# A change to a kernel

A Trainium2 kernel in raw Bass. Each change is traced through the code before it is run; then its result is given, and at the end why.

## The inputs

From the reference program:

~~~python
D_MODEL = 1024
BATCH = 1
SEQ = 512
DEPTH = 2
DEC_BATCH = 8
DEC_SEQ = 16
PAST_LEN = 256
CHUNK = 64
Q_BLOCK = 128
N_A = DEPTH // 2
N_B = DEPTH - N_A
SB_HEADS = 16
SB_HEAD_DIM = D_MODEL // SB_HEADS
SB_WIDTH = SB_HEADS * SB_HEAD_DIM
DA_HEADS = 8
DA_HEAD_DIM = D_MODEL // (2 * DA_HEADS)
DA_V_DIM = 2 * DA_HEAD_DIM
DA_WIDTH = DA_HEADS * DA_V_DIM
DA_QK_WIDTH = DA_HEADS * 2 * DA_HEAD_DIM
ROT_DIM = DA_HEAD_DIM // 4
ROPE_THETA = 500000.0
NORM_EPS = 1e-6
MASK_VALUE = -1e30
kernel_name = "yoco_stickbreak_diffattn_stream_step"
_drawn_inputs = setup_inputs
def setup_inputs(seed: int = 0) -> dict:
    key = jax.random.key(seed)
    ks = jax.random.split(key, 32)
    f32 = jnp.float32
    D = D_MODEL
    sd = D ** -0.5
    def nrm(k, shape, s=1.0):
        return jax.random.normal(k, shape, f32) * s
    def gain(k, shape):
        return 1.0 + 0.05 * jax.random.normal(k, shape, f32)
    return {
        "x_prompt": nrm(ks[0], (BATCH, SEQ, D)),
        "x_sample": nrm(ks[1], (DEC_BATCH, DEC_SEQ, D)),
        "c_prompt": nrm(ks[2], (BATCH, D)),
        "c_sample": nrm(ks[3], (DEC_BATCH, D)),
        "cache_a_k": nrm(ks[4], (N_A, DEC_BATCH, PAST_LEN, SB_HEADS, SB_HEAD_DIM)),
        "cache_a_v": nrm(ks[5], (N_A, DEC_BATCH, PAST_LEN, SB_HEADS, SB_HEAD_DIM)),
        "cache_b_k": nrm(ks[6], (DEC_BATCH, PAST_LEN, DA_HEADS, 2, DA_HEAD_DIM)),
        "cache_b_v": nrm(ks[7], (DEC_BATCH, PAST_LEN, DA_HEADS, DA_V_DIM)),
        "ln_pre_a": gain(ks[8], (N_A, D)),
        "ln_post_a": gain(ks[9], (N_A, D)),
        "mod_w_a": nrm(ks[10], (N_A, D, 3 * D), sd),
        "mod_b_a": nrm(ks[11], (N_A, 3 * D), 0.02),
        "w_in_a": nrm(ks[12], (N_A, D, 4 * SB_WIDTH), sd),
        "w_out_a": nrm(ks[13], (N_A, SB_WIDTH, D), SB_WIDTH ** -0.5),
        "ln_kv": gain(ks[14], (D,)),
        "mod_w_kv": nrm(ks[15], (D, 2 * D), sd),
        "mod_b_kv": nrm(ks[16], (2 * D,), 0.02),
        "w_kv_b": nrm(ks[17], (D, DA_QK_WIDTH + DA_WIDTH), sd),
        "ln_pre_b": gain(ks[18], (N_B, D)),
        "ln_post_b": gain(ks[19], (N_B, D)),
        "mod_w_b": nrm(ks[20], (N_B, D, 3 * D), sd),
        "mod_b_b": nrm(ks[21], (N_B, 3 * D), 0.02),
        "w_in_b": nrm(ks[22], (N_B, D, DA_QK_WIDTH + DA_WIDTH), sd),
        "w_out_b": nrm(ks[23], (N_B, DA_WIDTH, D), DA_WIDTH ** -0.5),
        "lambda_q1": nrm(ks[24], (N_B, DA_HEAD_DIM), 0.1),
        "lambda_k1": nrm(ks[25], (N_B, DA_HEAD_DIM), 0.1),
        "lambda_q2": nrm(ks[26], (N_B, DA_HEAD_DIM), 0.1),
        "lambda_k2": nrm(ks[27], (N_B, DA_HEAD_DIM), 0.1),
        "subln_b": gain(ks[28], (N_B, DA_V_DIM)),
    }
def setup_inputs(seed=0):
    import zlib
    import numpy as np
    out = dict(_drawn_inputs(seed))
    spreads = {}
    factors = {'mod_b_kv': 2.701, 'lambda_q1': 5.746, 'lambda_k1': 8.0}
    for name, (base, spread) in spreads.items():
        noise = np.random.default_rng([zlib.crc32(name.encode()), seed]).standard_normal(out[name].shape)
        drawn = base * np.exp(spread * noise) if base else spread * noise
        out[name] = __import__('jax').numpy.asarray(drawn.astype(out[name].dtype))
    for name, factor in factors.items():
        out[name] = (out[name] * factor).astype(out[name].dtype)
    return out
~~~

## The kernel

This version passes the check below. Parts that the changes do not touch are left out, as marked.

~~~python
import math
from contextlib import ExitStack
import numpy as np
import concourse.bass as bass
from concourse import mybir
from concourse.alu_op_type import AluOpType as ALU
F32 = mybir.dt.float32
BF16 = mybir.dt.bfloat16
F32R = mybir.dt.float32r
ACT = mybir.ActivationFunctionType
AX = mybir.AxisListType
P = 128
D = 1024
KT = D // P
SEQ = 512
NT = SEQ // P
NSEQ = 8
NEW = 16
TT = NT + 1
TOK = TT * P
PAST = 256
PK = PAST // P
KEYS = PAST + NEW
PAIRS = 8
HD = 64
NC = 512
ROWS = 1 + NSEQ
# ... lines 28 to 65 left out
def build(nc, i, o):
    ctx = ExitStack()
    with ctx:
# ... lines 69 to 78 left out
        X, RA, RB, RC, RD, KN = (region(20) for _ in range(6))
        WR, RH = region(16), region(5)
        def tok(r):
            return r.rearrange("p (t n) -> p t n", t=TT)
        def feat(r):
            return r.rearrange("p (k n) -> p k n", k=KT)
# ... lines 85 to 89 left out
        hhl = sb("h_parts", [P, 2, KT, TOK], F32R)
        whl = sb("w_parts", [P, 2, 2, 2 * NC], F32R)
        hhi, hlo = hhl[:, 0], hhl[:, 1]
        x = tok(X)
        wraw = [sub(WR, 4 * b, 2 * NC) for b in range(2)]
        mraw = [cut(WR, 8 + 4 * b, k=2, n=NC) for b in range(2)]
        G = [sb(f"gate_{l}", [P, 2, D]) for l in "ab"]
        modT = sb("modT", [P, 6, KT, ROWS])
        const = sb("const", [P, C_N])
        ident = const[:, C_ID:C_ID + P]
        maskf = cut(WR, 12, n=3 * P + NEW)
        maskb = sb("maskb", [P, 2 * P + NEW + P], BF16)
        mask_sb, mask_da = maskb[:, 0:P], maskb[:, P:2 * P]
        mask_new, identb = maskb[:, 2 * P:2 * P + NEW], maskb[:, 2 * P + NEW:]
        lnT = sb("lnT", [P, 3, KT])
        biasT = sb("biasT", [P, 6, KT])
# ... lines 106 to 114 left out
        first = [cut(r, 0, k=KT, n=NC) for r in (RA, RB, RC, RD)]
        cT, cin = cut(RH, 0, k=KT, r=32), cut(RH, 1, k=KT, r=ROWS)
        lamv = cut(RH, 1.5, a=4, d=HD)
        gvec = [[sub(X, 8 * l + 4 * b, D) for b in range(2)] for l in range(2)]
        def msum(m):
            return sub(RH, 3, NC) if m % 2 == 0 else sub(RC, 16, NC) if m < 4 else sub(X, 16, NC)
# ... lines 121 to 125 left out
        junk = [sub(RH, 2 * b, NC) for b in range(2)]
        qz = cut(WR, 8, b=2, h=2, n=NC)
        AT = cut(KN, 0, h=2, j=NT, q=NC)
        vst = cut(KN, 16, b=2, j=NT, n=P)
        beta, stay, ex = cut(X, 0, b=4, n=NC), cut(X, 8, b=4, n=NC), cut(X, 16, b=2, n=NC)
        pr, wT = cut(KN, 0, b=2, c=2, n=NC), cut(KN, 8, b=2, n=NC)
# ... lines 132 to 149 left out
        ps = [ctx.enter_context(nc.psum_tensor(f"bank{b}", [P, NC], F32)) for b in range(8)]
# ... lines 151 to 173 left out
        def piece(w, c, s):
            return w.rearrange("(k p) n -> p k n", p=P)[:, 2 * s:2 * s + 2, NC * c:NC * (c + 1)]
# ... lines 176 to 182 left out
        A0, YA, B0, YB = 0, 6, 8, 14
        dst_of = {"ak": knat, "av": v, "aq": qnat, "bk": kbn, "bv": vb, "bq": qbn}
        freed, count = {}, {"act": 0, "dve": 0}
        for ci, (kind, _, _) in enumerate(chunks):
            for t in range(TT):
                engines = ("act", "dve") if kind[0] == "y" else (("act", "dve")[t % 2],)
                freed[ci, t] = []
                for e in engines:
                    count[e] += 1
# ... lines 192 to 198 stand in the diff
            task_end.append(len(tasks))
# ... lines 200 to 206 stand in the diff
        s_maskb, s_silu_c, s_cz, s_lam, s_lamx, s_sub = (sem(n) for n in (
            "masks_cast", "silu_c", "c_zeroed", "lambda_dots", "lambda_exp", "subln_scaled"))
        s_gb, s_first = sem("gate_vectors_in"), [sem(f"first_in{n}") for n in range(4)]
        s_w, s_mw = [sem(f"weights_in{b}") for b in range(2)], [sem(f"mod_weights_in{b}") for b in range(2)]
        s_whi, s_wlo, s_wu = sem("w_high"), sem("w_low"), sem("w_slot_used")
        s_mu, s_macc, s_msum, s_mout, s_mdone = (sem(n) for n in (
            "mod_slot_used", "mod_first_summed", "mod_partial_read", "mod_out", "mod_read"))
        s_dve = sem("dve_chain")
# ... lines 215 to 219 left out
        s_hhi, s_hlo, s_hhs, s_hls = sem("h_high"), sem("h_low"), sem("h_high_samples"), sem("h_low_samples")
# ... lines 221 to 227 left out
        s_ghi, s_glo, s_g, s_gr = ([sem(f"g_{n}_{l}") for l in "ab"] for n in ("w_high", "w_low", "projected", "read"))
# ... lines 229 to 253 left out
        def wait_chunk_read(eng, ci):
            for t in (TT - 2, TT - 1):
                wait_read(eng, ci, t)
# ... lines 257 to 263 stand in the diff
        for st, groups, banks in STAGES:
            tr_of[st] = []
            for g, grp in enumerate(groups):
                affine = st in ("xa", "xb")
                engines = ["dve"] if (affine and grp[0] == "s") or st == "og" else ["act", "dve"] if st == "xb" \
                    else [("act", "dve")[g % 2]]
                tr_of[st].append((len(uses), grp))
                uses.append((engines, banks[g % len(banks)]))
        def tr_done(n, e):
            return sum(e in u for u, _ in uses[:n + 1])
        def wait_tr_read(eng, n):
            for e in uses[n][0]:
                eng.wait_ge({"act": s_trA, "dve": s_trV}[e], tr_done(n, e))
        def wait_group_read(eng, st, grp):
            wait_tr_read(eng, next(n for n, g in tr_of[st] if g == grp))
        def wait_stage_read(eng, st):
            n = tr_of[st][-1][0]
# ... lines 281 to 284 left out
            kind, k = grp
            return dst[:, k, 0:SEQ] if kind == "p" else dst[:, 4 * k:4 * k + 4, SEQ:TOK]
        def tr_bank(n, grp):
# ... lines 288 to 295 stand in the diff
        for idx in range(len(ALL)):
            beside.setdefault((A0 + 2, idx + 1) if idx < 7 else (A0 + 3, idx - 6), []).append(("ka", idx))
            beside.setdefault((YB - 2, idx // 2), []).append(("kb", idx))
        for idx in range(len(HALVES[0])):
            beside.setdefault((YA - 1, idx + 1), []).append(("q1a", idx))
            beside.setdefault((YB - 1, idx + 3), []).append(("q1b", idx))
        H_BASE = {"xa": 0, "ya": KT, "kv": 2 * KT, "b": 3 * KT, "yb": 4 * KT}
        h_src = {"xa": h32a, "ya": feat(RB), "kv": hkv32, "b": hb32, "yb": gT}
        def split_ready(eng, name, k):
            if name in ("xa", "kv"):
                st = "xa" if name == "xa" else "xb"
                wait_group_read(eng, st, ("p", k))
                wait_group_read(eng, st, ("s", k // 4))
            elif name == "ya":
                eng.wait_ge(s_gate, k + 1)
            elif name == "b":
                wait_slot_used(eng, SL * 11 + k // 2)
            else:
# ... lines 314 to 321 stand in the diff
        block = ctx.enter_context(nc.Block())
        @block.sync
        def _(sp):
            sp.dma_start(cin, i["cT"]).then_inc(s_c, 16)
            sp.dma_start(const[:, :], i["consts"]).then_inc(s_const, 16)
            sp.dma_start(first[0], i["mod_w_a"][0].rearrange("(k p) n -> p k n", p=P)[:, :, 0:NC]).then_inc(s_first[0], 16)
            sp.dma_start(x[:, 0:NT, :], i["x_prompt"].rearrange("b (t p) n -> p (b t) n", p=P)).then_inc(s_x, 16)
            sp.dma_start(x[:, NT, :], i["x_sample"].rearrange("s q n -> (s q) n")).then_inc(s_x, 16)
            sp.dma_start(maskf, i["masks"]).then_inc(s_mask, 16)
            sp.dma_start(lnT[:, :, :], i["lnT"]).then_inc(s_vec, 16)
# ... lines 332 to 348 stand in the diff
                sp.dma_start(gvec[l][0], bias[0, 2 * D:3 * D].partition_broadcast(P)).then_inc(s_gb, 16)
                sp.dma_start(gvec[l][1], ln[0].partition_broadcast(P)).then_inc(s_gb, 16)
            sp.wait_ge(s_maskb, 1)
            for n in range(SL * YA):
# ... lines 353 to 355 left out
                for b in range(2):
                    m = order[4 + 2 * ci + b]
                    sp.dma_start(mraw[b], piece(mods[m][1], mods[m][2], s)).then_inc(s_mw[b], 16)
                if 2 <= n + 2 < SL * YA:
                    load(n + 2)
            def gates(l, slots):
                def one(p, b):
                    sp.dma_start(wraw[b].rearrange("p (k n) -> p k n", k=KT), gcols[l][:, :, bass.ts(p, P)]).then_inc(s_gw[l][b], 16)
# ... lines 364 to 370 left out
            gates(0, SL * YA)
# ... lines 372 to 382 left out
            load(SL * YA)
            load(SL * YA + 1)
# ... lines 385 to 397 left out
            for n in range(SL * YA + 2, SL * B0 + 2):
# ... lines 399 to 415 left out
            def load_caches(first, b, out, key=True):
                s = first + b
# ... lines 418 to 424 left out
                if out:
                    rows_out(first + (b - 2), b)
# ... lines 427 to 442 left out
            sp.wait_ge(s_tr, tr_of["og"][-1][0] + 1)
# ... lines 444 to 453 left out
        def _(pool):
# ... lines 455 to 465 left out
            def stage_q(p, b, src, done, scores, per):
                pool.wait_ge(scores, p * per + (HEAD - per))
                for h in range(2):
                    rows = slice(HD * h, HD * (h + 1))
# ... lines 470 to 481 left out
            pool.wait_ge(s_mu, SL * YA)
# ... lines 483 to 485 left out
            wait_stage_read(pool, "q1a")
# ... lines 487 to 499 left out
            def residual(layer):
                pool.wait_ge(s_xr, 32 + 16 * layer)
                for t in range(TT):
                    pool.wait_ge(s_ys, layer * TT + t + 1)
                    nc.gpsimd.tensor_tensor(x[:, t, 0:NC], x[:, t, 0:NC], ysb[:, t, 0:NC], ALU.add).then_inc(s_x2p, 1)
# ... lines 505 to 526 left out
        def _(act):
# ... lines 528 to 531 left out
            nc.scalar.activation(cT[:, :, 0:ROWS], cin, ACT.Silu).then_inc(s_silu_c, 1)
            act.wait_ge(s_lam, 1)
            nc.scalar.activation(small[:, 2:4], small[:, 0:2], ACT.Exp).then_inc(s_lamx, 1)
            def square_sums(stage, dst, ready):
                for t in range(TT):
                    ready(t)
                    nc.scalar.activation(dst[:, t, :], x[:, t, :], ACT.Square,
                                         accum_out=ss[:, TT * stage + t:TT * stage + t + 1]).then_inc(s_ss, 1)
                act.wait_ge(s_var, stage + 1)
                nc.scalar.activation(ss[:, TT * stage:TT * (stage + 1)], ss[:, TT * stage:TT * (stage + 1)],
                                     ACT.Sqrt).then_inc(s_sqrt, 1)
                act.wait_ge(s_rstd, stage + 1)
                for t in NORM_ACT:
                    nc.scalar.activation(dst[:, t, :], x[:, t, :], ACT.Copy, scale=rstd[:, TT * stage + t:TT * stage + t + 1])\
                        .then_inc(s_xhA, 1)
            def w_high(n):
                if n >= SL * len(chunks):
                    return
                act.wait_ge(s_w[n % 2], 16 * (n // 2 + 1))
                if n >= 2:
                    wait_slot_used(act, n - 2)
                nc.scalar.activation(whl[:, n % 2, 0, :], wraw[n % 2], ACT.Copy).then_inc(s_whi, 1)
            def h_high(name, k):
                split_ready(act, name, k)
                n = h_columns(name)
                nc.scalar.activation(hhi[:, k, n], h_src[name][:, k, n], ACT.Copy).then_inc(s_hhi, 1)
# ... lines 558 to 560 left out
            def y_scale(layer, t):
                act.wait_ge(s_yr, layer * TT + t + 1)
                act.wait_ge(s_pjV, freed[(YA, YB)[layer], t][1][1])
                nc.scalar.activation(ysb[:, t, 0:NC], ysb[:, t, 0:NC], ACT.Copy, scale=yvar[:, 0, t:t + 1]).then_inc(s_ys, 1)
            def read(ci):
                kind, c = chunks[ci][0], chunks[ci][2]
                for t in range(TT):
                    for e, v_ in freed[ci, t]:
# ... lines 569 to 579 left out
                        else:
                            nc.scalar.activation(dst_of[kind][:, t, NC * (c % 2):NC * (c % 2 + 1)], ps[t][:, :],
                                                 ACT.Copy).then_inc(s_pjA, 1)
            def read_group(stage, idx, dst):
                n, grp = tr_of[stage][idx]
# ... lines 585 to 587 left out
            def stream(c0, c1, split=1, ahead=0):
                for n in range(SL * c0, SL * c1):
                    if SL * c0 + split <= n + 1 < SL * c1 + ahead:
                        w_high(n + 1)
                    for stage, idx in beside_slot(n):
                        read_group(stage, idx, tr_out[stage])
                    if n % SL == SL - 1:
                        read(n // SL)
                    if n // SL == 11:
                        for k in range(2 * (n % SL), 2 * (n % SL) + 2):
                            h_high("b", k)
            def affine(dst, k, bank, vs):
                nc.scalar.activation(dst, bank, ACT.Identity, bias=modT[:, vs, k, 0:1], scale=modT[:, vs + 1, k, 0:1])\
                    .then_inc(s_trA, 1)
            act.wait_ge(s_x, 32)
# ... lines 603 to 619 stand in the diff
            def g_high(l, p, b):
                act.wait_ge(s_gw[l][b], (p - b) * 8 + 16)
                act.wait_ge(s_g[l], p * 2 + (HEAD - 2))
# ... lines 623 to 626 left out
            wait_stage_read(act, "q2a")
            wait_chunk_read(act, 5)
            act.wait_ge(s_mdone, len(tasks))
# ... lines 630 to 695 left out
            w_high(SL * YA)
            act.wait_ge(s_gr[0], HEAD + 2 * PAIRS)
            for k in range(KT):
                nc.scalar.activation(gT[:, k, :], gT[:, k, :], ACT.Silu).then_inc(s_gact, 1)
                if k >= 1:
                    h_high("ya", k - 1)
            h_high("ya", KT - 1)
            stream(YA, B0, ahead=1)
# ... lines 704 to 707 left out
            w_high(SL * B0 + 1)
            modulate("xb", "kv", hkv32, 2)
            act.wait_ge(s_xs, 16 * TT)
            stream(B0, YB, 2)
# ... lines 712 to 729 left out
            def pair_b(p, b, more):
                for u in range(NT):
                    if u < NT - 1:
                        exps(p, u + 1)
                    elif more:
# ... lines 735 to 745 left out
            for idx in range(len(HALVES[1])):
# ... lines 747 to 764 left out
            def sample_b(s, b, more, tile=None, silus=()):
# ... lines 766 to 775 left out
                if tile is not None:
# ... lines 777 to 791 left out
            head_root(slice(0, NT * PAIRS), 1)
            act.wait_ge(s_gr[1], HEAD + 2 * PAIRS)
            w_high(SL * YB)
            sample_b(NSEQ - 1, 1, False, silus=(0, 1))
            silu(2)
            w_high(SL * YB + 1)
            silu(3)
            h_high("yb", 0)
            silu(4)
            h_high("yb", 1)
            for k in (5, 6, 7):
                silu(k)
            h_high("yb", 2)
            act.wait_ge(s_oin, 16)
            squares(NT)
            h_high("yb", 3)
            h_high("yb", 4)
            head_root(slice(NT * PAIRS, TT * PAIRS), 2)
            for k in (5, 6, 7):
                h_high("yb", k)
            for j in range(2):
                wait_group_read(act, "og", ("s", j))
                part = (slice(None), slice(4 * j, 4 * j + 4), slice(SEQ, TOK))
                nc.scalar.activation(hhi[part], gT[part], ACT.Copy).then_inc(s_hhs, 1)
            stream(YB, len(chunks), 2)
# ... lines 817 to 820 left out
        def _(dve):
# ... lines 822 to 829 left out
            nc.vector.memset(cT[:, :, ROWS:32], 0.0).then_inc(s_cz, 1)
            def norm(stage, dst):
                a, b = TT * stage, TT * (stage + 1)
                dve.wait_ge(s_ss, b)
                nc.vector.tensor_scalar(ss[:, a:b], ss[:, a:b], 1.0 / D, EPS, ALU.mult, ALU.add).then_inc(s_var, 1)
                dve.wait_ge(s_sqrt, stage + 1)
                nc.vector.reciprocal(rstd[:, a:b], ss[:, a:b]).then_inc(s_rstd, 1)
                dve.wait_ge(s_rstd, stage + 1)
# ... lines 838 to 840 left out
            def read_partial(m):
                if m >= 2:
                    dve.wait_ge(s_mout, task_end[m - 2 if m < 6 else 2 * m - 7])
                if m < 4:
# ... lines 845 to 851 stand in the diff
                dve.wait_ge(s_mout, n + 1)
                if c < 4:
                    vi = {"a": 0, "kv": 2, "b": 4}[group] + c // 2
                    k = slice(4 * (c % 2), 4 * (c % 2) + 4)
                    dst = modT[:, vi, k, :]
                    bias = biasT[:, vi, k].unsqueeze(2).to_broadcast([P, 4, ROWS])
                    src = mod_bank(n)[:, 0:4 * ROWS].rearrange("p (k r) -> p k r", k=4)
                    if vi % 2 == 0:
                        nc.vector.tensor_tensor(dst, src, bias, ALU.add).then_inc(s_mdone, 1)
                    else:
                        link(nc.vector.tensor_tensor(dst, src, bias, ALU.add))
                        ln = lnT[:, vi // 2, k].unsqueeze(2).to_broadcast([P, 4, ROWS])
                        link(nc.vector.tensor_scalar(dst, dst, 1.0, None, ALU.add))
                        nc.vector.tensor_tensor(dst, dst, ln, ALU.mult).then_inc(s_mdone, 1)
                else:
                    layer = 0 if group == "a" else 1
                    half = slice(NC * (c - 4), NC * (c - 3))
                    dve.wait_ge(s_gb, 64)
                    dst = G[layer][:, r, half]
                    link(nc.vector.tensor_tensor(dst, ps[7][:, :], gvec[layer][0][:, half], ALU.add))
                    nc.vector.tensor_tensor(dst, dst, gvec[layer][1][:, half], ALU.mult).then_inc(s_mdone, 1)
            def w_low(n):
                if n >= SL * len(chunks):
                    return
                dve.wait_ge(s_whi, n + 1)
                nc.vector.tensor_tensor(whl[:, n % 2, 1, :], wraw[n % 2], whl[:, n % 2, 0, :].bitcast(F32), ALU.subtract)\
                    .then_inc(s_wlo, 1)
            def h_low(name, k):
                dve.wait_ge(s_hhi, H_BASE[name] + k + 1)
                n = h_columns(name)
                nc.vector.tensor_tensor(hlo[:, k, n], h_src[name][:, k, n], hhi[:, k, n].bitcast(F32), ALU.subtract)\
                    .then_inc(s_hlo, 1)
# ... lines 884 to 886 left out
            def residual(layer, t):
# ... lines 888 to 891 left out
                dve.wait_ge(s_pjV, freed[(YA, YB)[layer] + 1, t][1][1])
                nc.vector.scalar_tensor_tensor(x[:, t, NC:D], ysb[:, t, NC:D], yvar[:, 0, t:t + 1], x[:, t, NC:D],
                                               ALU.mult, ALU.add).then_inc(s_x2, 1)
            def read(ci):
                kind, c = chunks[ci][0], chunks[ci][2]
                for t in range(TT):
                    for e, v_ in freed[ci, t]:
# ... lines 899 to 901 left out
                        if kind[0] == "y":
                            dst = ysb[:, t, NC * c:NC * (c + 1)]
                            dve.wait_ge(s_pjA, freed[ci, t][0][1])
                        else:
                            dst = dst_of[kind][:, t, NC * (c % 2):NC * (c % 2 + 1)]
                        if kind[0] == "y" and c == 1:
                            y_variance(int(ci >= YB), t)
                        if kind[0] == "y":
                            gate = G[int(ci >= YB)][:, int(t == NT), NC * c:NC * (c + 1)]
# ... lines 911 to 915 left out
            def read_group(stage, idx, dst):
                n, grp = tr_of[stage][idx]
# ... lines 918 to 920 left out
            def stream(c0, c1, split=1, ahead=0):
                for n in range(SL * c0, SL * c1):
                    ci, s = divmod(n, SL)
                    if SL * c0 + split <= n + 1 < SL * c1 + ahead:
                        w_low(n + 1)
                    if n == SL * (YB - 1):
                        wait_chunk_read(dve, YB - 2)
                        rotate(qbn, gate0, 0, PAIRS)
                    for stage, idx in beside_slot(n):
                        read_group(stage, idx, tr_out[stage])
                    todo = tasks_of(ci - 1) if ci < YA else []
                    if s < len(todo):
                        finish_task(todo[s])
                    if s == SL - 1:
                        if ci < YA:
                            read_partial(4 + ci)
                        read(ci)
                    if ci == 11:
                        h_low("b", 2 * s)
                        h_low("b", 2 * s + 1)
                    if n == SL * 10 - 1:
                        wait_chunk_read(dve, 9)
                        rotate(kbn, gate0, 0, 2 * PAIRS)
# ... lines 944 to 951 left out
                                                const[:, C_M0:C_M0 + 1], ALU.mult, ALU.add))
            link(nc.vector.tensor_scalar(subs[:, :], subs[:, :], 1.0 - LAMBDA_INIT, None, ALU.mult))
            read_partial(0)
# ... lines 955 to 968 stand in the diff
                src = ps[uses[n][1]][:, :].rearrange("p (k s q) -> p k s q", k=4, q=NEW)
                sc, sh = (modT[:, vs + a, k, 1:ROWS].unsqueeze(3).to_broadcast([P, 4, NSEQ, NEW]) for a in (1, 0))
                link(nc.vector.tensor_tensor(d, src, sc, ALU.mult))
                return nc.vector.tensor_tensor(d, d, sh, ALU.add)
            def prompt_affine(dst, n, k, vs):
                return nc.vector.tensor_scalar(dst[:, k, 0:SEQ], ps[uses[n][1]][:, :], modT[:, vs + 1, k, 0:1],
                                               modT[:, vs, k, 0:1], ALU.mult, ALU.add)
            for idx, (n, (kind, k)) in enumerate(tr_of["xa"]):
# ... lines 977 to 987 stand in the diff
                x1, x2 = h4[:, :, :, 0:HALF], h4[:, :, :, HALF:ROT]
                cs, sn = (const[:, c_:c_ + TT * HALF].rearrange("p (t d) -> p t d", t=TT).unsqueeze(2)
# ... lines 990 to 993 left out
                nc.vector.tensor_tensor(tm[1], x2, sn, ALU.mult)
                link(nc.vector.tensor_tensor(tm[2], x1, sn, ALU.mult))
# ... lines 996 to 1002 stand in the diff
                read_group("q2a", idx, qT)
            dve.wait_ge(s_stored["ak"], 32)
# ... lines 1005 to 1060 left out
            def take_o(s):
                dve.wait_ge(c_ot, s + (HEAD + 1))
                for h in range(2):
                    rows = slice(HD * h, HD * (h + 1))
# ... lines 1065 to 1067 left out
            def sample_a(s, b, first=False):
                read_k(ktc, c_kt, c_krV, s + 1, 1 - b)
                if not first:
# ... lines 1071 to 1082 left out
            w_low(SL * YA)
            dve.wait_ge(c_od, HEAD + NSEQ)
            for k in range(KT):
                dve.wait_ge(s_gact, k + 1)
                nc.vector.tensor_tensor(qT[:, k, :], qT[:, k, :], gT[:, k, :], ALU.mult).then_inc(s_gate, 1)
                if k >= 1:
                    h_low("ya", k - 1)
            h_low("ya", KT - 1)
            stream(YA, B0, ahead=1)
            residual(0, NT)
            norm(1, xh2)
            for idx, (n, (kind, k)) in enumerate(tr_of["xb"]):
                if idx == 4:
                    w_low(SL * B0 + 1)
                dve.wait_ge(s_tr, n + 1)
                if kind == "p":
                    dve.wait_ge(s_trA, tr_done(n, "act"))
                    prompt_affine(hb32, n, k, 4).then_inc(s_trV, 1)
# ... lines 1101 to 1109 stand in the diff
            rotate(qbn, gate0, PAIRS, 2 * PAIRS)
            dve.wait_ge(s_stored["bk"], 32)
            def maxes(p, u):
# ... lines 1113 to 1133 left out
            def pair_b(p, b, more):
                for u in range(NT):
# ... lines 1136 to 1138 left out
                    elif more:
# ... lines 1140 to 1143 left out
            for idx in range(len(HALVES[1])):
# ... lines 1145 to 1183 left out
            def head_variance(c0, c1):
                dve.wait_ge(s_oss, HEAD + c1)
                c = slice(PAIRS * c0, PAIRS * c1)
                nc.vector.tensor_scalar(osum[:, c], osum[:, c], 1.0 / P, EPS, ALU.mult, ALU.add).then_inc(s_ov, 1)
            def head_norm(n, c0, c1):
                c = slice(PAIRS * c0, PAIRS * c1)
# ... lines 1190 to 1195 left out
            def gate_groups(groups):
                for n, grp in groups:
                    dve.wait_ge(s_tr, n + 1)
                    dve.wait_ge(s_gact, KT + (KT if grp[0] == "s" else grp[1] + 1))
# ... lines 1200 to 1203 left out
            w_low(SL * YB)
            og = tr_of["og"]
            gate_groups(og[0:2])
            h_low("yb", 0)
            gate_groups(og[2:3])
            h_low("yb", 1)
            w_low(SL * YB + 1)
            gate_groups(og[3:4])
            h_low("yb", 2)
# ... lines 1213 to 1215 left out
            h_low("yb", 3)
            gate_groups(og[6:8])
            h_low("yb", 4)
            head_norm(2, NT, TT)
            gate_groups(og[8:10])
            for j in range(2):
                dve.wait_ge(s_hhs, j + 1)
                part = (slice(None), slice(4 * j, 4 * j + 4), slice(SEQ, TOK))
                nc.vector.tensor_tensor(hlo[part], gT[part], hhi[part].bitcast(F32), ALU.subtract).then_inc(s_hls, 1)
            for k in (5, 6, 7):
                h_low("yb", k)
            stream(YB, len(chunks), 2)
            residual(1, NT)
        @block.tensor
        def _(pe):
            for s in (a_z, a_t, a_av, c_kt, c_z, c_t, c_av, c_ot, b_s, b_t, b_o, d_kt, d_s, d_wt, d_o, *s_g):
                pe.sem_inc(s, HEAD)
            mm, tp = nc.tensor.matmul, nc.tensor.transpose
            def parts(out, a, w, start, stop):
                (ah, al), (wh, wl) = a, w
                mm(out, ah, wh, start=start, stop=False)
                mm(out, ah, wl, start=False, stop=False)
                return mm(out, al, wh, start=False, stop=stop)
            def second(n):
                pos, r = tasks[n]
                pe.wait_ge(s_msum, sum_of(pos) + 1)
                if n:
                    pe.wait_ge(s_mdone, n)
                m, c, bank = msum(sum_of(pos)), mods[order[pos]][2], mod_bank(n)
                rows = slice(0, P) if pos < 4 else slice(HD * (pos % 2), HD * (pos % 2) + HD)
                if c < 4:
                    for f in range(4):
                        last = mm(bank[:, ROWS * f:ROWS * (f + 1)], m[rows, P * f:P * (f + 1)],
                                  const[rows, C_SEL:C_SEL + ROWS], start=True, stop=True)
                else:
                    c0 = (C_EXP, C_EXS)[r]
                    last = mm(bank[:, :], const[rows, c0:c0 + P], m[rows], start=True, stop=True)
# ... lines 1253 to 1263 stand in the diff
                n = SL * ci + s
                if s == 0 and ci:
                    pe.wait_ge(s_msum, 4 + ci)
                for b in range(2):
                    pe.wait_ge(s_mw[b], 16 * (n + 1))
                    for kk in range(2):
                        j = 2 * b + kk
                        last = mm(ps[5][32 * j:32 * j + 32, :], cT[:, 2 * s + kk, :], mraw[b][:, kk, :],
                                  start=s == 0, stop=s == SL - 1, skip_group_check=True)
                last.then_inc(s_mu, 1)
            def turn(stage, idx):
                src = tr_src[stage]
                n, (kind, k) = tr_of[stage][idx]
                same = [m for m in range(n) if uses[m][1] == uses[n][1]]
                if same:
                    wait_tr_read(pe, same[-1])
                if stage == "og":
                    pe.wait_ge(s_og, NT if kind == "p" else TT)
                for b in range(4):
                    t, f = (b, k) if kind == "p" else (NT, 4 * k + b)
                    if stage in ("xa", "xb"):
                        ready, mine = (s_xh, NORM_DVE) if t in NORM_DVE else (s_xhA, NORM_ACT)
                        pe.wait_ge(ready, len(mine) * int(stage == "xb") + mine.index(t) + 1)
                    last = tp(ps[uses[n][1]][:, P * b:P * (b + 1)], src[:, t, P * f:P * (f + 1)], ident)
                last.then_inc(s_tr, 1)
            tr_src = {"xa": xh, "ka": knat, "q1a": qnat, "q2a": qnat, "xb": xh2, "kb": kbn, "q1b": qbn, "q2b": qbn, "og": obuf}
            natural_ready = {"ka": lambda: wait_chunk_read(pe, A0 + 1), "q1a": lambda: wait_chunk_read(pe, YA - 2),
                             "kb": lambda: pe.wait_ge(s_rot, 1), "q1b": lambda: pe.wait_ge(s_rot, 2)}
            def project(ci, name):
                steps = [(k, t) for k in range(KT) for t in range(TT)]
                if ci >= YA:
                    steps[-2 * TT:] = [(k, t) for t in range(TT) for k in (KT - 2, KT - 1)]
                if ci == YB:
                    late = [(k, NT) for k in range(KT // 2)]
                    early = [(k, t) for k in range(KT // 2) for t in range(NT)]
                    steps = early + late + steps[TT * KT // 2:]
                for k, t in steps:
                    s, kk = divmod(k, 2)
                    n = SL * ci + s
                    if t == 0:
                        if kk == 0:
                            pe.wait_ge(s_wlo, n + 1)
                        for stage, idx in beside.get((ci, k), []):
                            if idx == 0:
# ... lines 1308 to 1313 stand in the diff
                        wait_read(pe, ci - 1, t)
                    w = [whl[:, n % 2, a, :].rearrange("p (k n) -> p k n", k=2)[:, kk, :] for a in range(2)]
                    tt = slice(P * t, P * (t + 1))
                    last = parts(ps[t][:, :], (hhi[:, k, tt], hlo[:, k, tt]), w, k == 0, k == KT - 1)
                    if k == KT - 1:
                        last.then_inc(s_pj, 1)
                    if kk == 0 or t < NT:
                        continue
                    if s < SL - 1:
                        last.then_inc(s_wu, 1)
                    if ci < YA:
                        side_mods(ci, s)
                    todo = tasks_of(ci - 1) if ci < YA else []
                    if s < len(todo):
                        if todo[s] == 4:
                            wait_stage_read(pe, "xa")
# ... lines 1330 to 1343 stand in the diff
                second(n)
            def gate(l, p, b, n):
                half, kq = divmod(n, 4)
# ... lines 1347 to 1350 left out
                w = [whl[:, b, a, :].rearrange("p (k n) -> p k n", k=KT) for a in range(2)]
                for k in (2 * kq, 2 * kq + 1):
                    tt = slice(320 * half, 320 * (half + 1))
                    last = parts(ps[7][:, 0:320], (w[0][:, k, :], w[1][:, k, :]), (hhi[:, k, tt], hlo[:, k, tt]),
                                 k == 0, k == KT - 1)
                if kq == 3:
                    last.then_inc(s_g[l], 1)
            pe.wait_ge(s_mdone, len(tasks))
            pe.wait_ge(s_maskb, 1)
            wait_chunk_read(pe, YA - 1)
            wait_stage_read(pe, "q1a")
            pe.wait_ge(s_zero, 4)
            def scores_a(p, b, u):
# ... lines 1364 to 1368 left out
                mm(ps[u % 4][:, 0:w], qz[:, b, h, P * q:P * (q + 1)], kT[:, p, 0:w], start=True, stop=True)
                mm(ps[u % 4][:, P * q:w], identb, mask_sb, start=False, stop=True, skip_group_check=True).then_inc(a_z, 1)
            def turn_a(p, u):
# ... lines 1372 to 1374 left out
                for j in range(q + 1):
                    last = tp(ps[4 + u % 2][:, P * j:P * (j + 1)], beta[:, u % 4, P * j:P * (j + 1)], ident)
                last.then_inc(a_t, 1)
            def values_a(p, b):
# ... lines 1379 to 1381 left out
                for j in range(NT):
                    for h in range(2):
                        last = mm(ps[6][HD * h:HD * (h + 1), P * j:SEQ], vst[:, b, j, HD * h:HD * (h + 1)],
                                  AT[:, h, j, P * j:SEQ], start=j == 0, stop=True, skip_group_check=True)
                last.then_inc(a_av, 1)
# ... lines 1387 to 1399 left out
            for idx in range(len(HALVES[1])):
                turn("q2a", idx)
            wait_stage_read(pe, "q2a")
# ... lines 1403 to 1407 left out
            def turn_k(kcs, k_in, ready, done, s, b):
                pe.wait_ge(k_in[b], (s - b) * 8 + 16)
                for c in range(4):
                    pe.wait_ge(done[c % 2], s * 2 + (HEAD + c // 2))
                    for a in range(2):
                        for k in range(PK):
                            last = tp(ps[c % 2][:, PAST * a + P * k:PAST * a + P * (k + 1)],
                                      kcs[b][:, k, P * (2 * c + a):P * (2 * c + a + 1)], ident)
                    last.then_inc(ready, 1)
            def scores_s(s, ktcs, b, q, k_read, staged, ready, free, add_mask):
# ... lines 1418 to 1420 left out
                for g in range(2):
                    pe.wait_ge(free, s * 2 + (HEAD + g - 1))
                    for j in range(4):
                        last = mm(ps[2 + g][32 * j:32 * j + 32, 0:KEYS], q[:, 4 * g + j, :], ktcs[b][:, 4 * g + j, :],
                                  start=True, stop=True, skip_group_check=True)
                    if add_mask:
                        last = mm(ps[2 + g][:, PAST:KEYS], identb, mask_new, start=False, stop=True, skip_group_check=True)
                    last.then_inc(ready, 1)
            def turn_o(s, b):
                pe.wait_ge(c_or, s + (HEAD + 1))
                pe.wait_ge(c_od, s + HEAD)
                for g in range(2):
                    last = tp(ps[7][:, P * g:P * (g + 1)], so[:, b, P * g:P * (g + 1)], ident)
                last.then_inc(c_ot, 1)
            def sample_a(s, b, more, first=False):
                if more:
                    turn_k(kc, c_k, c_kt, (c_krA, c_krV), s + 1, 1 - b)
                if not first:
                    turn_o(s - 1, 1 - b)
                for g in range(2):
                    pe.wait_ge(c_mul, s * 2 + (HEAD + g + 1))
                    pe.wait_ge(c_at, s * 2 + (HEAD + g - 1))
                    for k in range(3):
                        w = P if k < 2 else NEW
                        last = tp(ps[4 + g][0:w, P * k:P * (k + 1)], sbeta[:, g, P * k:P * k + w], ident)
                    last.then_inc(c_t, 1)
# ... lines 1447 to 1451 left out
                for g in range(2):
                    pe.wait_ge(c_at, s * 2 + (HEAD + g + 1))
                    for k in range(3):
                        w = P if k < 2 else NEW
                        for j in range(4):
                            pair = slice(P * (4 * g + j), P * (4 * g + j + 1))
                            v_ = vc[b][:, k, pair] if k < 2 else vnew[b][0:NEW, pair]
                            last = mm(ps[6][32 * j:32 * j + 32, P * g:P * (g + 1)], sAT[0:w, g, k, 32 * j:32 * j + 32], v_,
                                      start=k == 0, stop=k == 2, skip_group_check=True)
                last.then_inc(c_av, 1)
# ... lines 1462 to 1465 left out
            sample_a(0, 0, True, first=True)
# ... lines 1467 to 1476 left out
            for ci in range(YA, B0):
# ... lines 1478 to 1485 left out
            def scores_b(p, b, u):
# ... lines 1487 to 1491 left out
                for c in range(2):
                    mm(ps[2 * (u % 2) + c][:, 0:w], qz[:, b, c, P * q:P * (q + 1)], kbT[:, p, 0:w], start=True, stop=True)
                    last = mm(ps[2 * (u % 2) + c][:, P * q:w], identb, mask_da, start=False, stop=True, skip_group_check=True)
                last.then_inc(b_s, 1)
            def turn_b(p, u):
                pe.wait_ge(b_w, p * NT + (HEAD + u + 1))
                pe.wait_ge(b_wt, p * NT + (HEAD + u - 1))
                for j in range(NT - u):
                    last = tp(ps[4 + u % 2][:, P * j:P * (j + 1)], pr[:, u % 2, 0, P * j:P * (j + 1)], ident)
                last.then_inc(b_t, 1)
            def values_b(p, u):
                pe.wait_ge(b_wt, p * NT + (HEAD + u + 1))
                pe.wait_ge(b_or, p * NT + (HEAD + u))
                for j in range(NT - u):
                    last = mm(ps[6][:, 0:P], wT[:, u % 2, P * j:P * (j + 1)], vb[:, j, bass.ts(p, P)],
                              start=j == 0, stop=j == NT - 1 - u)
                last.then_inc(b_o, 1)
# ... lines 1509 to 1531 left out
            def sample_b(s, b, more):
# ... lines 1533 to 1536 left out
                for k in range(3):
                    w = P if k < 2 else NEW
                    for g in range(2):
                        last = mm(ps[4][0:w, P * k:P * (k + 1)], spr[:, g, P * k:P * k + w], cmat[:, g, :],
                                  start=g == 0, stop=g == 1)
                last.then_inc(d_wt, 1)
# ... lines 1543 to 1548 left out
                for g in range(2):
                    for k in range(3):
                        w = P if k < 2 else NEW
                        for j in range(4):
                            hh = 4 * g + j
                            v_ = vcb[b][:, k, g, P * j:P * (j + 1)] if k < 2 else vnewb[b][0:NEW, g, P * j:P * (j + 1)]
                            last = mm(ps[5][32 * j:32 * j + 32, P * g:P * (g + 1)], swT[0:w, k, NEW * hh:NEW * hh + 32], v_,
                                      start=k == 0, stop=k == 2, skip_group_check=True)
                last.then_inc(d_o, 1)
# ... lines 1558 to 1599 left out
~~~

## The check

Each version is built for the chip and then run in the instruction-level simulator with its race detector on. The run must end, and the outputs must be finite and agree with the reference within bounds. A version can fail by a data race, a semaphore race, a deadlock, NaN or inf, wrong values, a read of memory that it has not written, or a refusal by the build. The simulator fills memory that was never written with NaN and refuses most reads of bytes that still belong to an earlier tile. The race detector takes semaphore waits and drains, with what follows from them, as order. Queue order serves between TensorE's matmuls and transposes, except in the row-tile case below; on another engine it does not order a compute instruction's write after an earlier compute instruction's read, whatever the distance. It also counts as data races, when nothing orders them, two engines on one PSUM bank and 32-partition quadrant, reads included; two matmuls from different row tiles of one tiling mode into one bank and quadrant; and two Pool instructions in which different Q7 cores both read or both write the same 16 partitions, the cores being counted from each operand's start partition. A wait on an engine's compute instruction covers its earlier compute instructions. Most reads of SBUF or PSUM bytes last written under another tensor's name are refused, padding included.

## Change 1, to the kernel above

~~~diff
--- before.py
+++ after.py
@@ -192,7 +192,7 @@
                     freed[ci, t].append((e, count[e]))
         mods = [("a", i["mod_w_a"][0], c) for c in range(6)] + [("kv", i["mod_w_kv"], c) for c in range(4)] \
             + [("b", i["mod_w_b"][0], c) for c in range(6)]
-        order = [0, 1, 2, 3, 4, 5, 14, 15, 6, 7, 8, 9, 10, 11, 12, 13]
+        order = [0, 2, 1, 3, 4, 5, 14, 15, 6, 7, 8, 9, 10, 11, 12, 13]
         tasks, task_end = [], []
         for pos, m in enumerate(order):
             tasks += [(pos, r) for r in range(1 if mods[m][2] < 4 else 2)]
@@ -200,7 +200,9 @@
         def sum_of(pos):
             return pos if pos < 4 else 4 + (pos - 4) // 2
         def mod_bank(n):
-            return ps[7] if n >= 4 else ps[2 + n % 2]
+            return ps[7] if n >= 2 else ps[2 + n]
+        def sum_bank(m):
+            return ps[m] if m < 2 else ps[7] if m < 4 else ps[5]
         def tasks_of(ci):
             return [n for n, (pos, _) in enumerate(tasks) if 0 <= ci < 6 and pos in (4 + 2 * ci, 5 + 2 * ci)]
         s_const, s_mask, s_x, s_c, s_vec = sem("const_in"), sem("mask_in"), sem("x_in"), sem("c_in"), sem("vectors_in")
@@ -257,7 +259,7 @@
         ALL = [("s", 0), ("s", 1)] + [("p", k) for k in range(KT)]
         MIXED = [("s", 0)] + [("p", k) for k in range(4)] + [("s", 1)] + [("p", k) for k in range(4, KT)]
         HALVES = [[("s", j)] + [("p", 4 * j + k) for k in range(4)] for j in range(2)]
-        STAGES = [("xa", MIXED, (6, 7)), ("ka", ALL, (6,)), ("q1a", HALVES[0], (6,)), ("q2a", HALVES[1], (4, 5, 6)),
+        STAGES = [("xa", MIXED, (6, 7, 6, 7, 6, 6, 7, 6, 7, 6)), ("ka", ALL, (6,)), ("q1a", HALVES[0], (6,)), ("q2a", HALVES[1], (4, 5, 6)),
                   ("xb", MIXED, (5, 6, 7)), ("kb", ALL, (5, 6, 7)), ("q1b", HALVES[0], (5, 6, 7)), ("q2b", HALVES[1], (4, 5, 6, 7)),
                   ("og", ALL[2:] + ALL[:2], (5, 6, 7))]
         tr_of, uses = {}, []
@@ -288,8 +290,9 @@
             b = ps[uses[n][1]]
             return b[:, :] if grp[0] == "p" else b[:, :].rearrange("p (a n) -> p a n", a=4)
         beside = {}
+        for k, idx in ((0, 4), (1, 5), (4, 7), (4, 8), (5, 9)):
+            beside.setdefault((A0, k), []).append(("xa", idx))
         for k, idx in ((0, 5), (0, 6), (1, 7), (1, 8), (2, 9)):
-            beside.setdefault((A0, k), []).append(("xa", idx))
             beside.setdefault((B0, k), []).append(("xb", idx))
         for k, idx in ((0, 4), (0, 5), (1, 6), (1, 7), (3, 8), (3, 9)):
             beside.setdefault((YB, k), []).append(("og", idx))
@@ -314,8 +317,10 @@
                 wait_group_read(eng, "og", ("p", k))
         def h_columns(name):
             return slice(0, SEQ if name == "yb" else TOK)
-        def split_behind(idx):
-            return {2: 0, 3: 1, 4: 2, 5: 3, 7: 4, 8: 5, 9: 6}.get(idx)
+        def split_behind(stage, idx):
+            if stage == "xa":
+                return {2: (0,), 3: (1,), 4: (2, 3), 6: (4,), 7: (5,), 8: (6,), 9: (7,)}.get(idx, ())
+            return {2: (0,), 3: (1,), 4: (2,), 5: (3,), 7: (4,), 8: (5,), 9: (6, 7)}.get(idx, ())
         tr_out = {"ka": kT, "q1a": qT, "kb": kbT, "q1b": qbT}
         def beside_slot(n):
             return [g for k in (2 * (n % SL), 2 * (n % SL) + 1) for g in beside.get((n // SL, k), []) if g[0] in tr_out]
@@ -332,17 +337,20 @@
             sp.dma_start(biasT[:, :, :], i["biasT"]).then_inc(s_vec, 16)
             sp.dma_start(lamv, i["lam"].partition_broadcast(P)).then_inc(s_vec, 16)
             sp.dma_start(subs[:, :], i["subln_b"].rearrange("a (n b) -> (a n) b", b=1)).then_inc(s_vec, 16)
-            for n in range(1, 4):
-                sp.dma_start(first[n], i["mod_w_a"][0].rearrange("(k p) n -> p k n", p=P)[:, :, NC * n:NC * (n + 1)])\
-                    .then_inc(s_first[n], 16)
+            def load_first(n):
+                cols = slice(NC * order[n], NC * (order[n] + 1))
+                sp.dma_start(first[n], i["mod_w_a"][0].rearrange("(k p) n -> p k n", p=P)[:, :, cols]).then_inc(s_first[n], 16)
             def load(n):
                 ci, s = divmod(n, SL)
                 if n >= 2:
                     sp.wait_ge(s_wlo, n - 1)
                 sp.dma_start(wraw[n % 2].rearrange("p (k n) -> p k n", k=2), piece(chunks[ci][1], chunks[ci][2], s))\
                     .then_inc(s_w[n % 2], 16)
+            load_first(1)
             load(0)
             load(1)
+            load_first(2)
+            load_first(3)
             sp.wait_ge(s_xhA, len(NORM_ACT))
             sp.wait_ge(s_xh, len(NORM_DVE))
             for l, (bias, ln) in enumerate(((i["mod_b_a"], i["ln_post_a"]), (i["mod_b_b"], i["ln_post_b"]))):
@@ -603,17 +611,19 @@
             square_sums(0, xh, lambda t: None)
             w_high(0)
             w_high(1)
-            act.wait_ge(s_mdone, 4)
             def modulate(stage, name, dst, vs):
                 for idx, (n, (kind, k)) in enumerate(tr_of[stage]):
+                    if stage == "xa" and idx in (0, 5):
+                        act.wait_ge(s_mdone, 2 if idx == 0 else 4)
                     if "act" in uses[n][0]:
                         act.wait_ge(s_tr, n + 1)
                         affine(dst[:, k, 0:SEQ], k, tr_bank(n, (kind, k)), vs)
-                    if split_behind(idx) is not None:
-                        h_high(name, split_behind(idx))
-                h_high(name, KT - 1)
+                    for k_ in split_behind(stage, idx):
+                        h_high(name, k_)
+                    if stage == "xa" and idx == 4:
+                        w_high(2)
             modulate("xa", "xa", h32a, 0)
-            stream(A0, YA, 2)
+            stream(A0, YA, 3)
             for idx in range(len(HALVES[1])):
                 read_group("q2a", idx, qT)
             act.wait_ge(s_stored["ak"], 32)
@@ -845,7 +855,7 @@
                     dve.wait_ge(s_macc, m + 1)
                 else:
                     dve.wait_ge(s_mu, SL * (m - 3))
-                nc.vector.tensor_copy(msum(m), ps[m % 2 if m < 4 else 5][:, :]).then_inc(s_msum, 1)
+                nc.vector.tensor_copy(msum(m), sum_bank(m)[:, :]).then_inc(s_msum, 1)
             def finish_task(n):
                 pos, r = tasks[n]
                 group, _, c = mods[order[pos]]
@@ -955,14 +965,11 @@
             finish_task(0)
             dve.wait_ge(s_x, 32)
             norm(0, xh)
-            for n in range(1, 4):
-                if n == 3:
-                    w_low(0)
-                read_partial(n)
-                finish_task(n)
-                if n == 1:
-                    dve.wait_ge(s_mask, 16)
-                    nc.vector.tensor_copy(maskb[:, :], maskf).then_inc(s_maskb, 1)
+            dve.wait_ge(s_mask, 16)
+            nc.vector.tensor_copy(maskb[:, :], maskf).then_inc(s_maskb, 1)
+            read_partial(1)
+            finish_task(1)
+            w_low(0)
             def sample_affine(dst, n, j, vs):
                 k = slice(4 * j, 4 * j + 4)
                 d = dst[:, k, SEQ:TOK].rearrange("p k (s q) -> p k s q", s=NSEQ)
@@ -977,11 +984,16 @@
                 if "dve" in uses[n][0]:
                     dve.wait_ge(s_tr, n + 1)
                     (prompt_affine if kind == "p" else sample_affine)(h32a, n, k, 0).then_inc(s_trV, 1)
-                if split_behind(idx) is not None:
-                    h_low("xa", split_behind(idx))
+                for k_ in split_behind("xa", idx):
+                    h_low("xa", k_)
                 if idx == 3:
                     w_low(1)
-            h_low("xa", KT - 1)
+                if idx == 4:
+                    read_partial(2)
+                    w_low(2)
+                    finish_task(2)
+                    read_partial(3)
+                    finish_task(3)
             def rotate(a, tmp, c0, c1):
                 c = c1 - c0
                 h4 = a[:, :, HD * c0:HD * c1].rearrange("p t (k d) -> p t k d", d=HD)
@@ -996,7 +1008,7 @@
                 link(nc.vector.tensor_tensor(x1, tm[0], tm[1], ALU.subtract))
                 link(nc.vector.tensor_tensor(tm[0], x2, cs, ALU.mult))
                 nc.vector.tensor_tensor(x2, tm[2], tm[0], ALU.add).then_inc(s_rot, 1)
-            stream(A0, YA, 2)
+            stream(A0, YA, 3)
             for n in tasks_of(YA - 1):
                 finish_task(n)
             for idx in range(len(HALVES[1])):
@@ -1101,9 +1113,8 @@
                 else:
                     sample_affine(hkv32, n, k, 2)
                     sample_affine(hb32, n, k, 4).then_inc(s_trV, 1)
-                if split_behind(idx) is not None:
-                    h_low("kv", split_behind(idx))
-            h_low("kv", KT - 1)
+                for k_ in split_behind("xb", idx):
+                    h_low("kv", k_)
             dve.wait_ge(s_xs, 16 * TT)
             stream(B0, YB, 2)
             wait_chunk_read(dve, YB - 1)
@@ -1253,11 +1264,11 @@
                 last.then_inc(s_mout, 1)
             def first_mod(n):
                 pe.wait_ge(s_first[n], 16)
-                if n >= 2:
-                    pe.wait_ge(s_msum, n - 1)
+                if n == 3:
+                    pe.wait_ge(s_mdone, 3)
                 for kk in range(2):
                     for j in range(4):
-                        last = mm(ps[n % 2][32 * j:32 * j + 32, :], cT[:, 4 * kk + j, :], first[n][:, 4 * kk + j, :],
+                        last = mm(sum_bank(n)[32 * j:32 * j + 32, :], cT[:, 4 * kk + j, :], first[n][:, 4 * kk + j, :],
                                   start=kk == 0, stop=kk == 1)
                 last.then_inc(s_macc, 1)
             def side_mods(ci, s):
@@ -1308,6 +1319,19 @@
                                 natural_ready[stage]()
                             turn(stage, idx)
                         pe.wait_ge(s_hlo, H_BASE[name] + k + 1)
+                    if ci == A0:
+                        if (k, t) == (1, 0):
+                            wait_tr_read(pe, tr_of["xa"][3][0])
+                            first_mod(2)
+                        elif (k, t) == (2, 0):
+                            second(2)
+                        elif (k, t) == (2, 3):
+                            first_mod(3)
+                        elif (k, t) == (3, 1):
+                            second(3)
+                        elif (k, t) == (3, 4):
+                            pe.wait_ge(s_mdone, 4)
+                            turn("xa", 6)
                     if t == NT and name == "yb":
                         pe.wait_ge(s_hls, k // 4 + 1)
                     if k == 0 and ci:
@@ -1330,14 +1354,14 @@
                         second(todo[s])
             pe.wait_ge(s_silu_c, 1)
             pe.wait_ge(s_const, 16)
-            for n in range(4):
-                if n == 3:
-                    turn("xa", 0)
-                    turn("xa", 1)
-                first_mod(n)
-                second(n)
-            for idx in range(2, 5):
-                turn("xa", idx)
+            first_mod(0)
+            second(0)
+            first_mod(1)
+            turn("xa", 0)
+            turn("xa", 1)
+            second(1)
+            turn("xa", 2)
+            turn("xa", 3)
             for ci in range(A0, YA):
                 project(ci, "xa")
             for n in tasks_of(YA - 1):
~~~

### Trace

1. The diff, hunk by hunk.
- `order` swaps chunks 1 and 2, so task 1 is chunk c=2 and task 2 is c=1.
- `mod_bank`: tasks 0 and 1 use ps[2] and ps[3], the rest ps[7]. `sum_bank`: sums 0 and 1 use ps[0] and ps[1], sums 2 and 3 use ps[7], later ones ps[5].
- STAGES "xa" gets an explicit bank list over 6 and 7. `beside` for A0 holds idx 4 at k=0, 5 at k=1, 7 and 8 at k=4, 9 at k=5.
- `split_behind` takes the stage and returns tuples.
- SP: `load_first`, with columns by `order`, is placed around `load(0)` and `load(1)`.
- ACT: the wait on `s_mdone` 4 becomes 2 at idx 0 and 4 at idx 5; `w_high(2)` moves after idx 4; stream split is 3.
- DVE: the mask cast moves; only tasks 0 and 1 are finished before the affines; sums 2 and 3, tasks 2 and 3 and `w_low(2)` come after idx 4.
- The kv splits use the tuples.
- PE: `first_mod` waits `s_mdone` 3 for n=3 only; `first_mod(2)`, `second(2)`, `first_mod(3)`, `second(3)` and turn 6 are placed inside project(A0).

2. Which modT parts do the tasks fill? With `vi = c // 2` and `k = 4 * (c % 2)`, task 0 (c=0) fills modT[:,0,0:4] and task 1 (c=2) fills modT[:,1,0:4]. Task 2 (c=1) fills modT[:,0,4:8] and task 3 (c=3) fills modT[:,1,4:8]. MIXED is s0, p0..p3, s1, p4..p7, so idx 0 to 4 need k 0..3 and idx 5 to 9 need k 4..7. ACT's thresholds 2 and 4 match. `load_first(1)` takes columns of chunk 2, consistent with pos 1.

3. Bank 7. The xa list gives idx 1, 3, 6 and 8 to bank 7 and the rest to bank 6. At (k=1, t=0), `wait_tr_read(pe, tr_of["xa"][3][0])` precedes `first_mod(2)`. `second(2)` waits `s_msum` 3, so the DVE copy of ps[7] is finished. `first_mod(3)` waits `s_mdone` 3, after task 2 has read ps[7]. `second(3)` waits `s_msum` 4. Turn 6 follows `pe.wait_ge(s_mdone, 4)`. PE and DVE alternate properly on this bank.

4. Banks 0..4 at project(A0), k=0. ps[0] and ps[1] were read before `s_msum` 1 and 2, on which second(0) and second(1) wait. The ps[2] read by task 0 is covered by second(1)'s wait on `s_mdone` 1. The ps[3] read by task 1 is covered by `s_wlo` 1, since w_low(0) follows finish_task(1) on DVE. Bank 5 is touched only by side_mods. These close.

5. Can the new nesting deadlock? PE at k=0 issues turn 4 after ACT has read idx 2, then waits `s_hlo` 1. DVE reaches h_low(0) at idx 2, w_low(1) at idx 3, and h_low(2) and h_low(3) at idx 4. PE at k=1 issues turn 5 after ACT's idx 4, then first_mod(2); DVE's read_partial(2) then gets `s_macc` 3. PE's last matmul of k=1 gives `s_wu` 1, which ACT's w_high(2) needs through `wait_slot_used(act, 0)`. DVE's w_low(2) then gets `s_whi` 3, and finish_task(2) gets `s_mout` 3 from second(2) at k=2. At (2,3) PE waits `s_mdone` 3, at (3,1) `s_msum` 4. h_low(3) is already done for k=3. No cycle appears. load(2) needs `s_maskb` and `s_wlo` 1, both reachable; lines 353-355 are left out.

6. Reused sum space: read_partial(2) waits `s_mout` task_end[0]=1 before overwriting RH 3; read_partial(3) waits 2 before RC 16. Both cover the PE reads. Where h32a lies is left out (it could matter for first[2] and first[3], now read later), so nothing is claimed about it.

7. Turn order: s_tr is counted by idx, and the PE order is 0, 1, 2, 3, then 4 (k=0), 5 (k=1), 6 (k=3, t=4), 7 and 8 (k=4), 9 (k=5). It is monotone, so the thresholds n+1 hold.

8. DVE reads modT itself in `sample_affine` and `prompt_affine`. What orders those after DVE's own finish_task writes? Before the change, finish_task(3) waited `s_mout` 4; PE's second(3) had waited `s_mdone` 3, so tasks 0..2 were covered for idx 0. Task 3's k 4..7 bytes were first read at idx 5, after h_low waits on `s_hhi`. ACT had produced those increments behind its `s_mdone` 4 wait. Every read was thus ordered through a semaphore.

9. Now idx 0. finish_task(1) ends with `nc.vector.tensor_tensor(dst, dst, ln, ALU.mult).then_inc(s_mdone, 1)` on modT[:,1,0:4]. Then come w_low(0), waiting `s_whi` 1, and `dve.wait_ge(s_tr, 1)`. w_high(0) comes before ACT's `s_mdone` wait, and PE issues turn 0 before second(1). Neither wait implies `s_mdone` 2. `link(nc.vector.tensor_tensor(d, src, sc, ALU.mult))` reads modT[:,1,0:4,1:9] with only w_low(0) in between.

10. idx 5 is tighter. After idx 4 the DVE runs finish_task(3), whose last instruction writes modT[:,1,4:8] and increments `s_mdone` to 4. The loop moves to idx 5, group ("s",1), engine dve. `dve.wait_ge(s_tr, 6)` is met by turn 5, issued at k=1, ahead of first_mod(2), so it cannot imply task 3. The very next vector instruction multiplies by `modT[:, 0 + 1, 4:8, 1:ROWS]`. The inner `link` calls cover only the add and the +1 scalar, not the final multiply. ACT and PE wait `s_mdone` 4; DVE does not. The Trainium skill's VectorE page says that the DRAIN does not make a same-engine read-after-write safe and that AWS's compiler treats one as needing a semaphore.

11. Does another DVE wait intervene? Between finish_task(3) and idx 5 the printed loop has only the `s_tr` wait. The write and the read of modT[:,1,4:8] are unordered on every schedule.

12. The rest: the xb splits in tuple form keep the old order with (6, 7) at idx 9. Streams from split 3 skip w_high(2) and w_low(2), which were issued already, so no duplicate exists.

13. Weighing: banks, counts and progress hold up. The modT read-after-write on DVE, first at idx 0 and adjacently at idx 5, lacks any semaphore order. The race detector should report it before values are compared.

Verdict before the run: it fails with a data race (chance of passing: 9 in 100).

### Result

The version failed with a data race.

~~~text
RaceCondition: Single-core race (core 0)
READ(modT) without proper synchronization with prior op WRITE(modT) which is DVE instruction #19, but this READ is only synchronized with DVE instructions through #18.
Prior Instruction I-2649 : DVE TensorTensor wait:S[dve_chain]>=7 out=[dt.float32@modT_set+72:[[432, 128], [1, 36]]] in=[dt.float32@modT_set+72:[[432, 128], [1, 36]], dt.float32@lnT_set:[[24, 128], [1, 4], [0, 9]]] op=AluOpType.mult  update:S[mod_read]++1
Current Instruction I-2653 : DVE TensorTensor wait:S[transposed]>=1 out=[dt.float32@arena_set+10752:[[36096, 128], [640, 4], [1, 128]]] in=[dt.float32@bank6_set:[[512, 128], [1, 512]], dt.float32@modT_set+73:[[432, 128], [9, 4], [1, 8], [0, 16]]] op=AluOpType.mult  update:S[dve_chain]++1
~~~

## Trying a fix

Step 9 found this. DVE #19, I-2649, is task 1's final multiply into modT (+72, `mod_read`); I-2653 is idx 0's `sample_affine`, reading +73 behind only `transposed` 1. DVE needs `s_mdone` 2 there and, for step 10's idx 5, 4.

~~~diff
--- before.py
+++ after.py
@@ -984,4 +984,6 @@
                 if "dve" in uses[n][0]:
                     dve.wait_ge(s_tr, n + 1)
+                    if idx in (0, 5):
+                        dve.wait_ge(s_mdone, 2 if idx == 0 else 4)
                     (prompt_affine if kind == "p" else sample_affine)(h32a, n, k, 0).then_inc(s_trV, 1)
                 for k_ in split_behind("xa", idx):
~~~

Tasks 0 and 1 are finished before idx 0, and tasks 2 and 3 before idx 5, so both waits count increments already issued on the same queue and cannot deadlock. They order every modT read of the xa affines on DVE. The remaining risk is a second fault behind the first, most likely in left-out arena aliases or `wait_slot_used`; the printed bank and count chains close. Chance of passing: 84 in 100.

The patched version passed the check.

The run confirms that the two waits suffice for this check; the patched version was not run on a chip, and idx 5 was not tested alone. The patch cures the fault, keeps the change whole and makes DVE await its own last multiply. Waits after `finish_task(1)` and `finish_task(3)` would also do. "behind only `transposed` 1" is too strong: `w_low(0)` also has `dve.wait_ge(s_whi, n + 1)`, which does not cover the write.

## Why change 1 failed

The rule comes from the check and the message: a DVE read of bytes that DVE wrote needs a semaphore wait or a drain that covers the write. In the passing kernel the bytes that the message names, the scales read at idx 0, were last written by task 2, and PE's `s_mdone` 3 before `second(3)` reached DVE through `s_mout` 4.

On a chip (not run), the skill's VectorE page measured stale same-engine reads between consecutive ops, and one intervening DVE op removed them. `w_low(0)` stands between the reported pair, so harm there is unclear. At idx 5 nothing intervenes, so stale values are possible.

The trace in hindsight. The forecast of the trace was right. Step 9 decided it: the message names exactly its pair.

Step 10's second race at idx 5 holds by the code but was not reported. The patched version does not have it, because its wait for 4 precedes that read.

One side remark is false. Step 4 says "Bank 5 is touched only by side_mods", yet `read_partial(m)` with m >= 4 copies `sum_bank(m)`, which is ps[5], on DVE. `s_mu` and the PE wait `pe.wait_ge(s_msum, 4 + ci)` order the two.

Steps 5 and 6 left doubts on omitted lines about `load(2)` and where h32a lies. The patched version passed with only the two `s_mdone` waits added, which settles both for this check.

To carry over. When a change reorders tasks or moves a consumer earlier on the same engine, check that each read of the produced bytes is still preceded by a wait or a drain that covers the producer's last write, since protection may have come indirectly from a later task's handshake.
